# A change to a kernel

A Trainium2 kernel in Tile. Each change is traced through the code before it is run; then its result is given, and at the end why.

## The inputs

From the reference program:

~~~python
D_MODEL = 1024
BATCH = 1
SEQ = 512
DEPTH = 2
CHUNK = 64
Q_BLOCK = 128
ROPE_THETA = 10000.0
LN_EPS = 1e-5
RMS_EPS = 1e-6
A_HEADS = 8
A_HEAD_DIM = 64
IDX_HEADS = 4
IDX_DIM = 64
TOPK_MAX = 256
B_HEADS = 8
B_NOPE = 64
B_ROPE = 32
B_V = 64
B_Q_RANK = 384
B_KV_RANK = 256
C_HEADS = 16
C_HEAD_DIM = D_MODEL // C_HEADS
D_FF = 2816
CONV_WIDTH = 3
EVEN_IN_SIZES = (A_HEADS * A_HEAD_DIM, A_HEAD_DIM, A_HEAD_DIM, IDX_HEADS * IDX_DIM, IDX_DIM, IDX_HEADS, B_Q_RANK, B_KV_RANK, B_ROPE)
EVEN_IN_DIM = sum(EVEN_IN_SIZES)
EVEN_OUT_DIM = A_HEADS * A_HEAD_DIM + B_HEADS * B_V
N_EVEN = (DEPTH + 1) // 2
N_ODD = DEPTH // 2
DEEPNORM_ALPHA = (2 * DEPTH) ** 0.25
DEEPNORM_BETA = (8 * DEPTH) ** -0.25
kernel_name = 'hybrid_dsa_mla_stickbreak_convffn_deepnorm'
_drawn_inputs = setup_inputs
def setup_inputs(seed: int = 0) -> dict:
    key = jax.random.key(seed)
    ks = iter(jax.random.split(key, 23))
    D = D_MODEL
    def nrm(shape, scale):
        return jax.random.normal(next(ks), shape, jnp.float32) * scale
    x = nrm((BATCH, SEQ, D), 1.0)
    c = nrm((BATCH, D), 1.0)
    offsets = jax.random.randint(next(ks), (BATCH, 1), 0, 64, dtype=jnp.int32) * CHUNK
    positions = (offsets + jnp.arange(SEQ, dtype=jnp.int32)[None, :]).astype(jnp.int32)
    return {
        'x': x,
        'c': c,
        'positions': positions,
        'mod_w': nrm((DEPTH, D, 6 * D), 0.1 * D ** -0.5),
        'mod_b': nrm((DEPTH, 6 * D), 0.02),
        'ln_mix_g': 1.0 + nrm((DEPTH, D), 0.02),
        'ln_mix_b': nrm((DEPTH, D), 0.02),
        'ln_ffn_g': 1.0 + nrm((DEPTH, D), 0.02),
        'ln_ffn_b': nrm((DEPTH, D), 0.02),
        'ev_w_in': nrm((N_EVEN, D, EVEN_IN_DIM), D ** -0.5),
        'ev_idx_k_g': 1.0 + nrm((N_EVEN, IDX_DIM), 0.02),
        'ev_idx_k_b': nrm((N_EVEN, IDX_DIM), 0.02),
        'ev_q_norm_g': 1.0 + nrm((N_EVEN, B_Q_RANK), 0.02),
        'ev_kv_norm_g': 1.0 + nrm((N_EVEN, B_KV_RANK), 0.02),
        'ev_w_uq': nrm((N_EVEN, B_Q_RANK, B_HEADS * (B_NOPE + B_ROPE)), B_Q_RANK ** -0.5),
        'ev_w_ukv': nrm((N_EVEN, B_KV_RANK, B_HEADS * (B_NOPE + B_V)), B_KV_RANK ** -0.5),
        'ev_w_out': nrm((N_EVEN, EVEN_OUT_DIM, D), DEEPNORM_BETA * EVEN_OUT_DIM ** -0.5),
        'od_w_qkv': nrm((N_ODD, D, 3 * C_HEADS * C_HEAD_DIM), D ** -0.5),
        'od_w_out': nrm((N_ODD, C_HEADS * C_HEAD_DIM, D), DEEPNORM_BETA * (C_HEADS * C_HEAD_DIM) ** -0.5),
        'ffn_w_up': nrm((DEPTH, D, 2 * D_FF), D ** -0.5),
        'ffn_conv_w': nrm((DEPTH, CONV_WIDTH, D_FF), CONV_WIDTH ** -0.5),
        'ffn_conv_b': nrm((DEPTH, D_FF), 0.02),
        'ffn_w_down': nrm((DEPTH, D_FF, D), DEEPNORM_BETA * D_FF ** -0.5),
    }
def setup_inputs(seed=0):
    import zlib
    import numpy as np
    out = dict(_drawn_inputs(seed))
    spreads = {}
    factors = {'mod_b': 2.793,
     'ev_idx_k_g': 8.0,
     'ev_idx_k_b': 8.0,
     'ev_q_norm_g': 8.0,
     'ev_kv_norm_g': 8.0,
     'ffn_conv_b': 8.0}
    for name, (base, spread) in spreads.items():
        noise = np.random.default_rng([zlib.crc32(name.encode()), seed]).standard_normal(out[name].shape)
        drawn = base * np.exp(spread * noise) if base else spread * noise
        out[name] = __import__('jax').numpy.asarray(drawn.astype(out[name].dtype))
    for name, factor in factors.items():
        out[name] = (out[name] * factor).astype(out[name].dtype)
    return out
~~~

## The kernel

This version passes the check below. Parts that the changes do not touch are left out, as marked.

~~~python
import math
from contextlib import ExitStack
import numpy as np
import concourse.bass as bass
import concourse.tile as tile
from concourse import mybir
from concourse._compat import with_exitstack
from concourse.masks import make_identity
F32 = mybir.dt.float32
F32R = mybir.dt.float32r
BF16 = mybir.dt.bfloat16
I32 = mybir.dt.int32
AF = mybir.ActivationFunctionType
ALU = mybir.AluOpType
PSUM = bass.MemoryType.PSUM
P = 128
D = 1024
S = 512
NT = S // P
KD = D // P
FF = 2816
NF = FF // P
AH, IH, BH, CH = 8, 4, 8, 16
ROUNDS = min(256, S // 4) // 8
ALPHA = 4.0 ** 0.25
LN_EPS = 1e-5
RMS_EPS = 1e-6
BIG = 1.0e30
NEG = -1.0e38
MARK = -3.0e38
B_SCALE = 96.0 ** -0.5
TWO_PI_PARTS = []
_rest = 2.0 * math.pi
for _bits in (5, 14, 22):
    _part = math.floor(_rest * 2.0 ** _bits) / 2.0 ** _bits
    TWO_PI_PARTS.append(_part)
    _rest -= _part
TWO_PI_PARTS.append(float(np.float32(_rest)))
MAGIC = 1.5 * 2.0 ** 23
PI_IN = 3.1415925
@with_exitstack
def tile_trunk(ctx: ExitStack, tc: tile.TileContext, t: dict):
    nc = tc.nc
    sb = ctx.enter_context(tc.tile_pool(name="sb", bufs=1))
    ps = ctx.enter_context(tc.tile_pool(name="ps", bufs=1, space=PSUM))
    count = [0]
    BUFS = {
        "raw": 2, "whl": 3, "t2": 7, "row": 2, "gate": 1, "mraw": 2, "acc": 1,
        "h": 1, "xres": 4, "V": 5, "y": 8, "qk": 4, "sa": 5,
    }
    def tl(tag, shape, dt=F32):
        count[0] += 1
        return sb.tile(shape, dt, tag=tag, name=f"{tag}_{count[0]}", bufs=BUFS[tag])
    def const(name, shape, dt=F32):
        return sb.tile(shape, dt, tag=name, name=name, bufs=1)
    small_n = [0]
    def small(shape, dt=F32, tag="sm", bufs=16):
        count[0] += 1
        return sb.tile(shape, dt, tag=tag, name=f"{tag}_{count[0]}", bufs=bufs)
    def mm():
        count[0] += 1
        return ps.tile([P, S], F32, tag="mm", name=f"mm_{count[0]}", bufs=4)
    def at():
        count[0] += 1
        return ps.tile([P, S], F32, tag="at", name=f"at_{count[0]}", bufs=4)
    def f32(ap):
        return ap.bitcast(F32)
    def mm3(out, terms, start=True, stop=True):
        n = len(terms)
        for i, (lh, ll, rh, rl) in enumerate(terms):
            nc.tensor.matmul(out, lhsT=lh, rhs=rh, start=start and i == 0, stop=False)
            nc.tensor.matmul(out, lhsT=lh, rhs=rl, start=False, stop=False)
            nc.tensor.matmul(out, lhsT=ll, rhs=rh, start=False, stop=stop and i == n - 1)
    def sub(eng, out, a, b):
        eng.tensor_tensor(out, a, b, ALU.subtract)
    def split(out_hi, out_lo, src, lo_eng):
        nc.scalar.copy(out_hi, src)
        sub(lo_eng, out_lo, src, f32(out_hi))
    def load_w(src, cols, lo_eng, shape=None):
        raw = tl("raw", [P, D])
        dst = raw[:, :cols]
        if shape is not None:
            dst = dst.rearrange("p (a b) -> p a b", a=shape)
        nc.sync.dma_start(dst, src)
        w = tl("whl", [P, 2, D], F32R)
        split(w[:, 0, :cols], w[:, 1, :cols], raw[:, :cols], lo_eng)
        return w
    ident = const("ident", [P, P])
    make_identity(nc, ident)
    identb = const("identb", [P, P], BF16)
    nc.vector.tensor_copy(identb[:], ident[:])
    ones = const("ones", [P, P])
    nc.vector.memset(ones[:], 1.0)
    scr = tl("t2", [P, S])
    nc.gpsimd.memset(scr[:, 0:P], -1.0)
    nc.gpsimd.memset(scr[:, P:2 * P], -1.0)
    nc.gpsimd.affine_select(scr[:, P:2 * P], scr[:, P:2 * P], [[-1, P]], ALU.is_ge, 0.0, base=0, channel_multiplier=1)
    negs = const("negs", [P, 2, P], F32R)
    nc.scalar.copy(negs[:].rearrange("p a b -> p (a b)"), scr[:, 0:2 * P])
    negones = negs[:, 0, :]
    negtri = negs[:, 1, :]
    nc.gpsimd.memset(scr[:, 2 * P:3 * P], -BIG)
    nc.gpsimd.affine_select(scr[:, 2 * P:3 * P], scr[:, 2 * P:3 * P], [[-1, P]], ALU.is_ge, 0.0, base=0, channel_multiplier=1)
    strict = const("strict", [P, P], BF16)
    nc.vector.tensor_copy(strict[:], scr[:, 2 * P:3 * P])
    edge = const("edge", [1, 2, P], BF16)
    nc.vector.memset(edge[:], 0.0)
    nc.vector.memset(edge[:, 0, 0:64], 1.0)
    nc.vector.memset(edge[:, 1, 64:P], -BIG)
    nhalf = const("nhalf", [P, 8])
    nc.vector.memset(nhalf[:], -0.5)
    halfpi = const("halfpi", [P, 1])
    nc.vector.memset(halfpi[:], math.pi / 2)
    cT = const("cT", [P, KD])
    nc.sync.dma_start(cT[:], t["cT"])
    ca = const("ca", [P, KD])
    nc.scalar.activation(ca[:], cT[:], AF.Silu)
    mbT = const("mbT", [P, 12, KD])
    lnT = const("lnT", [P, 8, KD])
    convT = const("convT", [P, 2, NF, 4])
    sm_in = const("sm_in", [P, 16])
    A_col = [const(f"A{i}", [P, KD]) for i in range(4)]
    B_col = [const(f"B{i}", [P, KD]) for i in range(4)]
    h = tl("h", [P, KD, 2, S], F32R)
    first = [mm(), mm(), mm(), mm(), at(), at(), at()]
    cs = at()
    for k in range(KD):
        m0 = [tl("y", [P, 4, 256]) for _ in range(2)]
        for i in range(2):
            nc.sync.dma_start(m0[i][:], t["m0"][k, :, 4 * i:4 * i + 4, :])
        xk = tl("qk", [P, S])
        nc.sync.dma_start(xk[:], t["xT"][:, k, :])
        if k == 0:
            nc.scalar.dma_start(mbT[:], t["mbT"])
            nc.scalar.dma_start(sm_in[:], t["sm_in"])
        w = load_w(t["wina"][k], 896, nc.gpsimd)
        acc = tl("acc", [P, S])
        nc.vector.tensor_scalar(acc[:, :256], m0[0][:, 0, :], ca[:, 0:1], None, ALU.mult)
        for r in range(1, 8):
            nc.vector.scalar_tensor_tensor(acc[:, :256], m0[r // 4][:, r % 4, :], ca[:, r:r + 1], acc[:, :256], ALU.mult, ALU.add)
        for i in range(2):
            nc.tensor.matmul(cs[:, 2 * k + i:2 * k + i + 1], lhsT=acc[:, i * P:(i + 1) * P], rhs=ones[:, 0:1], start=True, stop=True)
        nc.vector.scalar_tensor_tensor(A_col[0][:, k:k + 1], cs[:, 2 * k + 1:2 * k + 2], 1.0, mbT[:, 1, k:k + 1], ALU.add, ALU.add)
        nc.vector.tensor_tensor(B_col[0][:, k:k + 1], cs[:, 2 * k:2 * k + 1], mbT[:, 0, k:k + 1], ALU.add)
        hk = tl("t2", [P, S])
        nc.vector.tensor_scalar(hk[:], xk[:], A_col[0][:, k:k + 1], B_col[0][:, k:k + 1], ALU.mult, ALU.add)
        split(h[:, k, 0, :], h[:, k, 1, :], hk[:], nc.vector)
        for n in range(7):
            c = slice(n * P, (n + 1) * P)
            mm3(first[n][:], [(w[:, 0, c], w[:, 1, c], h[:, k, 0, :], h[:, k, 1, :])], start=k == 0, stop=k == KD - 1)
    nc.scalar.dma_start(lnT[:], t["lnT"])
    nc.scalar.dma_start(convT[:], t["convT"])
# ... lines 153 to 157 left out
    for i in range(2):
        r = tl("t2", [P, S])
        n = tl("t2", [P, S])
        nc.vector.tensor_scalar(r[:], posf[:], sm_in[:, i:i + 1], None, ALU.mult)
        nc.vector.tensor_scalar(n[:], r[:], 1.0 / (2 * math.pi), MAGIC, ALU.mult, ALU.add)
        nc.vector.tensor_scalar(n[:], n[:], MAGIC, None, ALU.subtract)
        for part in TWO_PI_PARTS:
            nc.vector.scalar_tensor_tensor(r[:], n[:], -part, r[:], ALU.mult, ALU.add)
        nc.vector.tensor_scalar(r[:], r[:], PI_IN, -PI_IN, ALU.min, ALU.max)
        tab = tl("qk", [P, 2, S])
        nc.scalar.activation(tab[:, 1, :], r[:], AF.Sin)
        nc.scalar.activation(n[:], r[:], AF.Abs)
        nc.scalar.activation(tab[:, 0, :], n[:], AF.Sin, bias=halfpi[:], scale=-1.0)
        tabs.append(tab)
    def rope(x1, x2, tab, parts, add_eng):
        a, b, c, d = [tl("t2", [P, S]) for _ in range(4)]
        for lo, hi, tb in parts:
            rr = slice(lo, hi)
            nc.vector.tensor_tensor(a[rr, :], x1[rr, :], tb[rr, 0, :], ALU.mult)
            nc.vector.tensor_tensor(b[rr, :], x2[rr, :], tb[rr, 1, :], ALU.mult)
            nc.vector.tensor_tensor(c[rr, :], x2[rr, :], tb[rr, 0, :], ALU.mult)
            nc.vector.tensor_tensor(d[rr, :], x1[rr, :], tb[rr, 1, :], ALU.mult)
        top = parts[-1][1]
        add_eng.tensor_tensor(a[:top, :], a[:top, :], b[:top, :], ALU.subtract)
        add_eng.tensor_tensor(c[:top, :], c[:top, :], d[:top, :], ALU.add)
        return a, c
    def stack_heads(r1, r2, out, lo_eng, scale=1.0):
        for pr in range(2):
            nat = tl("t2", [P, S])
            for j in range(2):
                hd = 2 * pr + j
                nc.sync.dma_start(nat[64 * j:64 * j + 32, :], r1[32 * hd:32 * hd + 32, :])
                nc.sync.dma_start(nat[64 * j + 32:64 * j + 64, :], r2[32 * hd:32 * hd + 32, :])
            o = out[pr]
            if scale != 1.0:
                nc.gpsimd.tensor_scalar(nat[:], nat[:], scale, 0.0, ALU.mult, ALU.add)
            nc.scalar.copy(o[0:64, 0, :], nat[0:64, :])
            nc.scalar.copy(o[64:P, 1, :], nat[64:P, :])
            sub(lo_eng, o[64:P, 0, :], nat[0:64, :], f32(o[0:64, 0, :]))
            sub(lo_eng, o[0:64, 1, :], nat[64:P, :], f32(o[64:P, 1, :]))
    full64 = [(0, P, tabs[0])]
    r1, r2 = rope(first[0], first[1], None, full64, nc.vector)
    iq = [tl("sa", [P, 2, S], F32R) for _ in range(2)]
    stack_heads(r1, r2, iq, nc.vector)
    k12 = [tl("t2", [P, S]) for _ in range(2)]
    nc.scalar.copy(k12[0][:], first[2][:])
    nc.scalar.copy(k12[1][:], first[3][:])
    rk1, rk2 = rope(first[2], first[3], None, [(0, 64, tabs[0]), (64, P, tabs[1])], nc.gpsimd)
    va = tl("t2", [P, 2, NT, 64], F32R)
    iwt = const("iwt", [P, NT, IH])
    ikn = tl("t2", [P, NT, 2, 32])
    mv = small([P, NT, 2], tag="mv4", bufs=1)
    kts = []
    for tp in range(2):
        kt = at()
        kts.append(kt)
        for j in range(2):
            tt = 2 * tp + j
            for i in range(2):
                nc.tensor.transpose(kt[:, (2 * j + i) * P:(2 * j + i + 1) * P], k12[i][:, tt * P:(tt + 1) * P], ident[:])
            ktv = kt[:, 2 * j * P:(2 * j + 2) * P].rearrange("p (a b) -> p a b", a=2)
            st = small([P, 6], tag="st6", bufs=4)
            nc.vector.bn_stats(st[:], ktv[:, :, 0:32])
            nc.vector.bn_aggr(mv[:, tt, :], st[:])
    rs4 = small([P, NT], tag="rs4", bufs=2)
    nc.vector.tensor_scalar(rs4[:], mv[:, :, 1], LN_EPS, None, ALU.add)
    nc.gpsimd.tensor_tensor(rs4[:], rs4[:], nhalf[:, :NT], ALU.pow)
    ikt = [at(), at()]
    for tt in range(NT):
        ktv = kts[tt // 2][:, 2 * (tt % 2) * P:(2 * (tt % 2) + 2) * P].rearrange("p (a b) -> p a b", a=2)
        nc.vector.tensor_scalar(ikn[:, tt, :, :], ktv[:, :, 0:32], mv[:, tt, 0:1], rs4[:, tt:tt + 1], ALU.subtract, ALU.mult)
        for i in range(2):
            nc.tensor.transpose(ikt[i][0:32, tt * P:(tt + 1) * P], ikn[:, tt, i, :], ident[:])
        nc.scalar.copy(va[:, 0, tt, :].rearrange("p (a b) -> p a b", a=2), ktv[:, :, 96:P])
        sub(nc.vector, va[:, 1, tt, :].rearrange("p (a b) -> p a b", a=2), ktv[:, :, 96:P], f32(va[:, 0, tt, :]).rearrange("p (a b) -> p a b", a=2))
        nc.vector.tensor_scalar(iwt[:, tt, :], ktv[:, 0, 80:84], IH ** -0.5, None, ALU.mult)
    ikx = [tl("t2", [P, S]) for _ in range(2)]
    for i in range(2):
        nc.scalar.activation(ikx[i][0:32, :], ikt[i][0:32, :], AF.Identity, bias=sm_in[0:32, 4 + i:5 + i], scale=sm_in[0:32, 2 + i:3 + i])
    ri1, ri2 = rope(ikx[0], ikx[1], None, [(0, 32, tabs[0])], nc.vector)
    def dup_key(a, b):
        nat = tl("t2", [P, S])
        for i in range(2):
            nc.sync.dma_start(nat[64 * i:64 * i + 32, :], a)
            nc.sync.dma_start(nat[64 * i + 32:64 * i + 64, :], b)
        o = tl("qk", [P, 2, S], F32R)
        split(o[:, 0, :], o[:, 1, :], nat[:], nc.vector)
        return o
    ik = dup_key(ri1[0:32, :], ri2[0:32, :])
    def stacked_qk(out, st, hh, qs, key, n):
        hs = 64 * hh
        nc.tensor.matmul(out, lhsT=st[:, hh, qs], rhs=key[:, 0, :n], start=True, stop=False)
        nc.tensor.matmul(out, lhsT=st[hs:hs + 64, hh, qs], rhs=key[hs:hs + 64, 1, :n], start=False, stop=True)
    big_a = tl("row", [P, D])
    big_b = tl("row", [P, D])
    slots = {
        1: (big_a[:, 768:1024], big_b[:, 576:704]),
# ... lines 255 to 258 left out
    for b in range(1, NT):
        n = (b + 1) * P
        qs = slice(b * P, (b + 1) * P)
        score, mask = slots[b]
        mask = mask.bitcast(BF16)
        for hd in range(IH):
            s_ps = at()
            stacked_qk(s_ps[:, :n], iq[hd // 2], hd % 2, qs, ik, n)
            rel = tl("t2", [P, S])
            nc.scalar.activation(rel[:, :n], s_ps[:, :n], AF.Relu, scale=0.125)
            if hd == 0:
                nc.vector.tensor_scalar(score, rel[:, :n], iwt[:, b, 0:1], None, ALU.mult)
            else:
                nc.vector.scalar_tensor_tensor(score, rel[:, :n], iwt[:, b, hd:hd + 1], score, ALU.mult, ALU.add)
        nc.vector.memset(score[0:64, n - 64:n], NEG)
        for _ in range(ROUNDS):
            m8 = small([P, 8], tag="m8", bufs=4)
            nc.vector.max(m8[:], score)
            nc.vector.match_replace(score, m8[:], score, MARK)
        nc.vector.tensor_scalar(mask, score, MARK, -BIG, ALU.not_equal, ALU.mult)
        masks.append(mask)
    mask0 = const("mask0", [P, P], BF16)
    nc.vector.memset(mask0[:], 0.0)
# ... lines 282 to 285 left out
    krn = tl("t2", [P, S])
    nc.sync.dma_start(krn[64:80, :], rk1[64:80, :])
    nc.sync.dma_start(krn[80:96, :], rk2[64:80, :])
    split(kr[64:96, 0, :], kr[64:96, 1, :], krn[64:96, :], nc.gpsimd)
    qa = [tl("xres", [P, 2, S], F32R) for _ in range(4)]
    r1, r2 = rope(first[4], first[5], None, full64, nc.gpsimd)
    stack_heads(r1, r2, qa[0:2], nc.gpsimd, 0.125)
    def proj(src, lo_eng):
        w = load_w(src, D, lo_eng)
        o = mm()
        mm3(o[:], [(w[:, 0, k * P:(k + 1) * P], w[:, 1, k * P:(k + 1) * P], h[:, k, 0, :], h[:, k, 1, :]) for k in range(KD)])
        return o
    lat32 = [tl("y", [P, 2, S]) for _ in range(3)]
    lat = [lat32[i // 2][:, i % 2, :] for i in range(5)]
    nc.scalar.copy(lat[0], first[6][:])
    for i in range(1, 5):
        o = proj(t["winb"][i - 1], nc.gpsimd)
# ... lines 303 to 306 left out
    hb = tl("h", [P, KD, 2, S], F32R)
    def rms(idx, n_feat, g0):
        m = len(idx)
        sq = []
        col = at()
# ... lines 312 to 333 left out
    def ytile(k):
        if yT[k] is None:
            yT[k] = tl("y", [P, 2, S], F32R)
        return yT[k]
# ... lines 338 to 354 left out
    for r in (r1, r2):
# ... lines 356 to 358 left out
        rhl.append(x)
    def softmax_transpose(s_ps, n, b, mask):
        p = tl("t2", [P, S])
        nm = small([P, 1])
# ... lines 363 to 380 left out
        return pt
    def put_y(o, head):
        y = ytile(head // 2)
        lo = 64 * (head % 2)
        nc.scalar.copy(y[lo:lo + 64, 0, :], o[0:64, :])
        sub(nc.vector, y[lo:lo + 64, 1, :], o[0:64, :], f32(y[lo:lo + 64, 0, :]))
# ... lines 387 to 427 left out
        acc = tl("acc", [P, S])
        cols = slice(part * D + half * S, part * D + (half + 1) * S)
# ... lines 430 to 462 left out
    def mod_gate(i):
        l, sub_i = i // 2, i % 2
        g = tl("gate", [P, D])
        gates[i] = g
        for half in range(2):
            acc = mod_acc(l, 3 * sub_i + 2, half, True)
            o = at()
            nc.tensor.matmul(o[:], lhsT=ones[:], rhs=acc[:], start=True, stop=True)
            nc.scalar.activation(g[:, half * S:(half + 1) * S], o[:], AF.Identity, bias=ones[:, 0:1])
            yield
    def ln_rows(i, after=None):
        rows = []
        for what in range(2):
            r = tl("row", [P, D])
            if after is not None:
                nc.gpsimd.tensor_copy(r[0:1, 0:1], after)
            nc.sync.dma_start(r[:], t["ln"][2 * i + what:2 * i + what + 1, :].broadcast_to((P, D)))
            if i < 3:
                nc.gpsimd.tensor_scalar(r[:], r[:], ALPHA, 0.0, ALU.mult, ALU.add)
            rows.append(r)
        return rows
    def ln_tile(i, tt, pss, x_in, rows, hn, xres):
        g1 = gates[i]
        r = [tl("t2", [P, S]) for _ in range(2)]
        st = small([P, 2, 6], tag="st", bufs=4)
        for half in range(2):
            c = slice(half * S, (half + 1) * S)
            nc.vector.tensor_tensor(r[half][:], pss[half][:], g1[:, c], ALU.mult)
            if i == 0:
                nc.vector.scalar_tensor_tensor(r[half][:], x_in[:, c], ALPHA, r[half][:], ALU.mult, ALU.add)
            else:
                nc.vector.tensor_tensor(r[half][:], r[half][:], x_in[:, c], ALU.add)
            nc.vector.bn_stats(st[:, half, :], r[half][:])
        mvt = small([P, 2], tag="mv", bufs=4)
        nc.vector.bn_aggr(mvt[:], st[:])
        rs = small([P, 2], tag="rs", bufs=4)
        nc.vector.tensor_scalar(rs[:, 0:1], mvt[:, 1:2], LN_EPS, None, ALU.add)
        nc.gpsimd.tensor_tensor(rs[:, 0:1], rs[:, 0:1], nhalf[:, 0:1], ALU.pow)
        ts_ = slice(tt * P, (tt + 1) * P)
        for half in range(2):
            c = slice(half * S, (half + 1) * S)
            nc.vector.tensor_scalar(r[half][:], r[half][:], mvt[:, 0:1], rs[:, 0:1], ALU.subtract, ALU.mult)
            if i == 3:
                nc.vector.tensor_tensor(r[half][:], r[half][:], rows[0][:, c], ALU.mult)
                nc.vector.tensor_tensor(r[half][:], r[half][:], rows[1][:, c], ALU.add)
                nc.sync.dma_start(t["out"][0, ts_, c], r[half][:])
        if i == 3:
            return
        for half in range(2):
            tr = at()
            hf = tl("t2", [P, 4, P])
            for j in range(4):
                nc.tensor.transpose(tr[:, j * P:(j + 1) * P], r[half][:, j * P:(j + 1) * P], ident[:])
            for j in range(4):
                k = 4 * half + j
                a, b_ = A_col[i + 1][:, k:k + 1], B_col[i + 1][:, k:k + 1]
                if j % 2 == 0:
                    nc.vector.tensor_scalar(hf[:, j, :], tr[:, j * P:(j + 1) * P], a, b_, ALU.mult, ALU.add)
                else:
                    nc.scalar.activation(hf[:, j, :], tr[:, j * P:(j + 1) * P], AF.Identity, bias=b_, scale=a)
            ks = slice(4 * half, 4 * half + 4)
            split(hn[:, ks, 0, ts_], hn[:, ks, 1, ts_], hf[:], nc.vector)
        xn = tl("xres", [P, D])
        for half in range(2):
            c = slice(half * S, (half + 1) * S)
            nc.gpsimd.tensor_tensor(xn[:, c], r[half][:], rows[0][:, c], ALU.mult)
            nc.gpsimd.tensor_tensor(xn[:, c], xn[:, c], rows[1][:, c], ALU.add)
        xres[tt] = xn
    TAIL = 2
    def out_proj(i, src, acts, x_in, rows):
        nk = len(acts)
        hn = tl("h", [P, KD, 2, S], F32R) if i < 3 else None
        xres = [None] * NT
        for g in range(2):
            toks = (2 * g, 2 * g + 1)
            banks = {(tt, half): (mm() if g == 0 else at()) for tt in toks for half in range(2)}
            def step(k, w, tt):
                ts_ = slice(tt * P, (tt + 1) * P)
                for half in range(2):
                    c = slice(half * S, (half + 1) * S)
                    mm3(banks[tt, half][:], [(acts[k][:, 0, ts_], acts[k][:, 1, ts_], w[:, 0, c], w[:, 1, c])], start=k == 0, stop=k == nk - 1)
            ws = {}
            for k in range(nk):
                w = load_w(src[k * P:(k + 1) * P, :], D, nc.vector)
                if k < nk - TAIL:
                    for tt in toks:
                        step(k, w, tt)
                else:
                    ws[k] = w
            for tt in toks:
                for k, w in ws.items():
                    step(k, w, tt)
                ln_tile(i, tt, [banks[tt, half] for half in range(2)], x_in[tt], rows, hn, xres)
        return hn, xres
    def drain(gens):
        for g in gens:
            for _ in g:
                pass
    def chain(*gens):
        for g in gens:
            yield from g
    def ffn_up(l, h, filler):
        U_TAGS = ["sa"] * BUFS["sa"] + ["V"] * BUFS["V"] + ["qk"] * BUFS["qk"] + ["y"] * BUFS["y"]
        us = []
        for f in range(NF):
            banks = []
            for half in range(2):
                w = load_w(t["wup"][l, f, :, half, :], D, nc.vector)
                o = mm()
                sizes = [(0, 256), (256, 512)] if f < 2 else [(0, 512)]
                for lo, hi in sizes:
                    mm3(o[:, lo:hi], [(w[:, 0, k * P:(k + 1) * P], w[:, 1, k * P:(k + 1) * P], h[:, k, 0, lo:hi], h[:, k, 1, lo:hi]) for k in range(KD)])
                banks.append(o)
            a, g = banks
            x = tl("t2", [P, S])
            cf = convT[:, l, f, :]
            nc.scalar.activation(x[:], a[:], AF.Identity, bias=cf[:, 3:4], scale=cf[:, 2:3])
            nc.vector.scalar_tensor_tensor(x[:, 1:], a[:, :S - 1], cf[:, 1:2], x[:, 1:], ALU.mult, ALU.add)
            nc.vector.scalar_tensor_tensor(x[:, 2:], a[:, :S - 2], cf[:, 0:1], x[:, 2:], ALU.mult, ALU.add)
            nc.scalar.activation(x[:], x[:], AF.Silu)
            nc.vector.tensor_tensor(x[:], x[:], g[:], ALU.mult)
            u = tl(U_TAGS[f], [P, 2, S], F32R)
            split(u[:, 0, :], u[:, 1, :], x[:], nc.vector)
            us.append(u)
            next(filler, None)
        drain([filler])
        return us
    drain([mod_gate(0), mod_cols(1)])
    late = f32(yT[0][0:1, 0, 0:1])
    rows = ln_rows(0, late)
    x_in = []
    for tt in range(NT):
        x = tl("xres", [P, D])
        nc.gpsimd.tensor_copy(x[0:1, 0:1], late)
        nc.sync.dma_start(x[:], t["x"][0, tt * P:(tt + 1) * P, :])
        x_in.append(x)
    h, xres = out_proj(0, t["w_out0"], yT, x_in, rows)
    rows = ln_rows(1)
# ... lines 601 to 605 left out
    def stick_head(hd, KS, QD, QL):
# ... lines 607 to 612 left out
        for grp in groups:
            b = at()
            z.append(b)
            for gi, (j, c0) in enumerate(grp):
                n = S - j * P
                js = slice(j * P, (j + 1) * P)
                last = gi == len(grp) - 1
                nc.tensor.matmul(b[:, c0:c0 + n], lhsT=KS[:, hh, js], rhs=QD[:, hh, j * P:], start=gi == 0, stop=False, skip_group_check=True)
                nc.tensor.matmul(b[:, c0:c0 + n], lhsT=KS[hr, hh, js], rhs=QL[hr, j * P:], start=False, stop=False, skip_group_check=True)
                nc.tensor.matmul(b[:, c0:c0 + P], lhsT=identb[:], rhs=strict[:], start=False, stop=last, skip_group_check=True)
            n = sum(S - j * P for j, _ in grp)
            x = tl("t2", [P, S])
            nc.scalar.activation(x[:, :n], b[:, :n], AF.Abs)
            nc.scalar.activation(x[:, :n], x[:, :n], AF.Exp, scale=-1.0)
            nc.scalar.activation(x[:, :n], x[:, :n], AF.Ln, bias=ones[:, 0:1])
            nc.vector.scalar_tensor_tensor(x[:, :n], b[:, :n], 0.0, x[:, :n], ALU.max, ALU.add)
            s = tl("sa", [P, 2, S], F32R)
            nc.vector.tensor_copy(s[:, 0, :n], x[:, :n])
            sub(nc.gpsimd, s[:, 1, :n], x[:, :n], f32(s[:, 0, :n]))
            sp.append(s)
        sA, sB, sC = sp
        plan = [
            (2, [(negtri, sC, 0, 0, 256), (negones, sB, 384, 128, 128)]),
            (1, [(negtri, sB, 0, 0, 384), (negones, sC, 0, 128, 256), (negones, sB, 384, 256, 128), (negtri, sB, 384, 384, 128)]),
            (0, [(negtri, sA, 0, 0, 512), (negones, sB, 0, 128, 384), (negones, sC, 0, 256, 256), (negones, sB, 384, 384, 128)]),
        ]
        av = [None] * 3
        for gi, ops in plan:
            b = z[gi]
            for oi, (mat, src, s0, d0, n) in enumerate(ops):
                for part in range(2):
                    nc.tensor.matmul(b[:, d0:d0 + n], lhsT=mat, rhs=src[:, part, s0:s0 + n], start=False, stop=oi == len(ops) - 1 and part == 1, skip_group_check=True)
            n = sum(S - j * P for j, _ in groups[gi])
            x = tl("t2", [P, S])
            nc.scalar.activation(x[:, :n], b[:, :n], AF.Exp)
# ... lines 648 to 650 left out
            av[gi] = a
        o = mm()
        vc = slice((hd % 8) * 64, (hd % 8) * 64 + 64)
        srcs = [(0, av[0], 0), (1, av[1], 0), (2, av[2], 0), (3, av[1], 384)]
        for j, a, c0 in srcs:
            n = S - j * P
            mm3(o[0:64, j * P:], [(vt[j][:, 0, vc], vt[j][:, 1, vc], a[:, 0, c0:c0 + n], a[:, 1, c0:c0 + n])], start=j == 0, stop=j == 3)
        put_y(o, hd)
    vt = None
    for half in range(2):
        cols = slice(2 * D + half * S, 2 * D + (half + 1) * S)
        vw = []
        for kp in range(4):
            raw_src = t["wqkv"][kp * 256:(kp + 1) * 256, cols].rearrange("(a p) c -> p a c", p=P)
            raw = tl("raw", [P, D])
            nc.sync.dma_start(raw[:].rearrange("p (a c) -> p a c", a=2), raw_src)
            w = [tl("y" if half else "y", [P, 2, S], F32R) for _ in range(2)]
            for a in range(2):
                split(w[a][:, 0, :], w[a][:, 1, :], raw[:, a * S:(a + 1) * S], nc.vector)
                vw.append(w[a])
        vt_new = []
        for tt in range(NT):
            ts_ = slice(tt * P, (tt + 1) * P)
            o = mm()
            mm3(o[:], [(h[:, k, 0, ts_], h[:, k, 1, ts_], vw[k][:, 0, :], vw[k][:, 1, :]) for k in range(KD)])
            v = tl("V", [P, 2, S], F32R)
            split(v[:, 0, :], v[:, 1, :], o[:], nc.vector)
            vt_new.append(v)
        vt = vt_new
        for pr in range(4 * half, 4 * half + 4):
            kp_ = proj(t["wqk"][8 + pr], nc.gpsimd)
            qp = proj(t["wqk"][pr], nc.gpsimd)
            KS = tl("qk", [P, 2, S], F32R)
            nc.scalar.copy(KS[0:64, 0, :], kp_[0:64, :])
            nc.scalar.copy(KS[64:P, 1, :], kp_[64:P, :])
            sub(nc.vector, KS[64:P, 0, :], kp_[0:64, :], f32(KS[0:64, 0, :]))
            sub(nc.vector, KS[0:64, 1, :], kp_[64:P, :], f32(KS[64:P, 1, :]))
            QD = tl("qk", [P, 2, S], F32R)
            for lo in (0, 64):
                nc.scalar.mul(QD[lo:lo + 64, 0, :], qp[0:64, :], 0.125)
                nc.scalar.mul(QD[lo:lo + 64, 1, :], qp[64:P, :], 0.125)
            QL = tl("t2", [P, S], F32R)
            for lo, hh in ((0, 0), (64, 1)):
                nc.vector.scalar_tensor_tensor(QL[lo:lo + 64, :], qp[lo:lo + 64, :], 0.125, f32(QD[lo:lo + 64, hh, :]), ALU.mult, ALU.subtract)
            for hh in range(2):
                stick_head(2 * pr + hh, KS, QD, QL)
            next(filler, None)
    drain([filler])
    h, xres = out_proj(2, t["w_out1"], yT, xres, rows)
    rows = ln_rows(3)
    us = ffn_up(1, h, mod_gate(3))
    out_proj(3, t["wdown"][1], us, xres, rows)
def lay_out(x, c, positions, mod_w, mod_b, ln_mix_g, ln_mix_b, ln_ffn_g, ln_ffn_b,
            ev_w_in, ev_idx_k_g, ev_idx_k_b, ev_q_norm_g, ev_kv_norm_g, ev_w_uq, ev_w_ukv, ev_w_out,
            od_w_qkv, od_w_out, ffn_w_up, ffn_conv_w, ffn_conv_b, ffn_w_down):
    cont = np.ascontiguousarray
    a = {}
    x = np.asarray(x)
    a["x"] = x
    a["xT"] = cont(x[0].T.reshape(KD, P, S).transpose(1, 0, 2))
    a["cT"] = cont(np.asarray(c).reshape(KD, P).T)
    a["pos"] = np.asarray(positions)
    mw = np.asarray(mod_w)
    a["mod_w"] = mw
    a["mod_b"] = np.asarray(mod_b)
    a["m0"] = cont(mw[0, :, :2 * D].reshape(KD, P, 2, KD, P).transpose(3, 1, 0, 2, 4).reshape(KD, P, KD, 256))
    a["mbT"] = cont(a["mod_b"].reshape(12, KD, P).transpose(2, 0, 1))
    ln = np.stack([np.asarray(v)[l] for l in range(2) for v in (ln_mix_g, ln_mix_b, ln_ffn_g, ln_ffn_b)])
    a["ln"] = cont(ln)
    a["lnT"] = cont(ln.reshape(8, KD, P).transpose(2, 0, 1))
    cw = np.concatenate([np.asarray(ffn_conv_w), np.asarray(ffn_conv_b)[:, None, :]], axis=1)
    a["convT"] = cont(cw.reshape(2, 4, NF, P).transpose(3, 0, 2, 1))
    inv64 = (10000.0 ** (-np.arange(0, 64, 2) / 64)).astype(np.float32)
    inv32 = (10000.0 ** (-np.arange(0, 32, 2) / 32)).astype(np.float32)
    sm = np.zeros((P, 16), np.float32)
    sm[:, 0] = np.tile(inv64, 4)
    sm[:, 1] = np.tile(inv32, 8)
    g, b = np.asarray(ev_idx_k_g)[0], np.asarray(ev_idx_k_b)[0]
    sm[:32, 2], sm[:32, 3] = g[:32], g[32:]
    sm[:32, 4], sm[:32, 5] = b[:32], b[32:]
    sm[:, 8:11] = np.asarray(ev_q_norm_g)[0].reshape(3, P).T
    sm[:, 11:13] = np.asarray(ev_kv_norm_g)[0].reshape(2, P).T
    a["sm_in"] = sm
    w = np.asarray(ev_w_in)[0]
    sizes = (512, 64, 64, 256, 64, 4, 384, 256, 32)
    ofs = np.concatenate([[0], np.cumsum(sizes)])
    qa, ka, va, iq, ik, iw, cq, ckv, kr = [w[:, ofs[i]:ofs[i + 1]] for i in range(9)]
    z = lambda n: np.zeros((D, n), np.float32)
    half = lambda m, n, i: m.reshape(D, n, 2, 32)[:, :, i].reshape(D, n * 32)
    qa4 = [qa[:, :256], qa[:, 256:]]
    k1 = np.concatenate([ik[:, :32], ka[:, :32], kr[:, :16], iw, z(12), va[:, :32]], axis=1)
    k2 = np.concatenate([ik[:, 32:], ka[:, 32:], kr[:, 16:], z(16), va[:, 32:]], axis=1)
    wina = np.concatenate([half(iq, 4, 0), half(iq, 4, 1), k1, k2, half(qa4[0], 4, 0), half(qa4[0], 4, 1), cq[:, :P]], axis=1)
    a["wina"] = cont(wina.reshape(KD, P, 896))
    tiles = lambda m, kd: cont(m.reshape(kd, P, m.shape[1] // P, P).transpose(2, 1, 0, 3).reshape(m.shape[1] // P, P, kd * P))
    a["winb"] = tiles(np.concatenate([cq[:, P:], ckv, half(qa4[1], 4, 0), half(qa4[1], 4, 1)], axis=1), KD)
    uq = np.asarray(ev_w_uq)[0].reshape(384, 8, 96)
    uqc = np.concatenate([uq[:, :, :64].reshape(384, 512), uq[:, :, 64:80].reshape(384, P), uq[:, :, 80:].reshape(384, P)], axis=1)
    a["wuq"] = tiles(uqc, 3)
    ukv = np.asarray(ev_w_ukv)[0].reshape(256, 8, 128)
    a["wuk"] = tiles(cont(ukv[:, :, :64].reshape(256, 512)), 2)
    a["wv"] = cont(ukv[:, :, 64:].reshape(2, P, 512).transpose(1, 0, 2).reshape(P, 1024))
    a["w_out0"] = np.asarray(ev_w_out)[0]
    a["w_out1"] = np.asarray(od_w_out)[0]
    qkv = np.asarray(od_w_qkv)[0]
    a["wqkv"] = qkv
    a["wqk"] = tiles(qkv[:, :2 * D], KD)
    up = np.asarray(ffn_w_up).reshape(2, KD, P, 2, NF, P)
    a["wup"] = cont(up.transpose(0, 4, 2, 3, 1, 5).reshape(2, NF, P, 2, D))
    a["wdown"] = np.asarray(ffn_w_down)
    return a
def kernel(**inputs):
    import concourse.bacc as _bacc
    from concourse.bass_utils import run_bass_kernel_spmd as _run
    nc = _bacc.Bacc("TRN2", target_bir_lowering=False, num_devices=1)
    arrays, aps = {}, {}
    for name, a in lay_out(**inputs).items():
        arrays[f"in_{name}_dram"] = a
        aps[name] = nc.dram_tensor(f"in_{name}_dram", a.shape, mybir.dt.from_np(a.dtype), kind="ExternalInput").ap()
    aps["out"] = nc.dram_tensor("out_0_dram", (1, S, D), F32, kind="ExternalOutput").ap()
    with tile.TileContext(nc) as tc:
        tile_trunk(tc, aps)
    r = _run(nc, [arrays], core_ids=[0])
    return r.results[0]["out_0_dram"]
~~~

## The check

Each version is built for the chip and then run in the instruction-level simulator with its race detector on. The run must end, and the outputs must be finite and agree with the reference within bounds. A version can fail by a data race, a semaphore race, a deadlock, NaN or inf, wrong values, a read of memory that it has not written, or a refusal by the build. The simulator fills memory that was never written with NaN and refuses most reads of bytes that still belong to an earlier tile. Tile gives a tile its slot at its first write; tiles of one tag take their slots in the order in which the code first writes them, while other ready work may be reordered; a deadlock over slots is found when the kernel is built. The race detector takes semaphore waits and drains, with what follows from them, as order. Queue order serves between TensorE's matmuls and transposes, except in the row-tile case below; on another engine it does not order a compute instruction's write after an earlier compute instruction's read, whatever the distance. It also counts as data races, when nothing orders them, two engines on one PSUM bank and 32-partition quadrant, reads included; two matmuls from different row tiles of one tiling mode into one bank and quadrant; and two Pool instructions in which different Q7 cores both read or both write the same 16 partitions, the cores being counted from each operand's start partition. A wait on an engine's compute instruction covers its earlier compute instructions. Most reads of SBUF or PSUM bytes last written under another tensor's name are refused, padding included.

## Change 1, to the kernel above

~~~diff
--- before.py
+++ after.py
@@ -1,3 +1,4 @@
+import heapq
 import math
 from contextlib import ExitStack
 import numpy as np
@@ -38,11 +39,253 @@
 TWO_PI_PARTS.append(float(np.float32(_rest)))
 MAGIC = 1.5 * 2.0 ** 23
 PI_IN = 3.1415925
+DEBUG = {}
+ENGINES = ("tensor", "vector", "scalar", "gpsimd", "sync")
+WRITES = ("out", "accum_out")
+DMA_RATE = 330.0
+HOP = 70.0
+class Op:
+    __slots__ = ("eng", "fn", "args", "kw", "prio", "reads", "writes", "deps", "succ", "need", "cost",
+                 "nbytes", "start", "end", "tiles", "opens", "idx", "ready")
+class Plan:
+    def __init__(self, nc):
+        self.nc = nc
+        self.ops = []
+        self.tiles = {}
+        self.bias = 0.0
+        for e in ENGINES:
+            setattr(self, e, _Engine(self, e))
+    def tile(self, pool, shape, dt, tag, name, bufs):
+        ap = pool.tile(shape, dt, tag=tag, name=name, bufs=bufs)
+        free = 1
+        for s in shape[1:]:
+            free *= s
+        nbytes = free * mybir.dt.size(dt)
+        self.tiles[ap.tensor.name] = {"tag": tag, "bufs": bufs, "bytes": nbytes, "ops": 0, "log": [],
+                                      "psum": pool is self.psum, "first": None}
+        return ap
+    def region(self, ap, t):
+        size = mybir.dt.size(ap.dtype)
+        dims = list(ap.ap)
+        row = t["bytes"]
+        gran = max(4, row // 512)
+        p0, pn = ap.start_partition(), dims[0][1]
+        off = (ap.offset * size) % row
+        starts = [off]
+        dims = [d for d in dims[1:] if d[1] > 1]
+        run = size
+        while dims and dims[-1][0] * size <= run:
+            run = max(run, dims[-1][0] * size * dims[-1][1])
+            dims.pop()
+        for step, n in dims:
+            starts = [s + i * step * size for s in starts for i in range(n)] if len(starts) * n <= 64 else starts
+            if len(starts) * n > 64 and n > 1:
+                run += step * size * (n - 1)
+        mask = 0
+        for s in starts:
+            a, b = s // gran, (s + run - 1) // gran
+            mask |= ((1 << (b - a + 1)) - 1) << a
+        out = 0
+        for q in range(p0 // 16, (p0 + pn + 15) // 16):
+            out |= mask << (512 * q)
+        return out
+    def record(self, eng, fn, args, kw):
+        op = Op()
+        op.eng, op.fn, op.args, op.kw = eng, fn, args, kw
+        op.idx = len(self.ops)
+        op.prio = op.idx + self.bias
+        op.deps = set()
+        op.succ = []
+        op.tiles = set()
+        op.opens = []
+        acc = []
+        for i, a in list(enumerate(args)) + list(kw.items()):
+            if not isinstance(a, bass.AP):
+                continue
+            t = self.tiles.get(a.tensor.name)
+            if t is None:
+                continue
+            write = i == 0 or i in WRITES
+            r = self.region(a, t)
+            if write and fn == "matmul" and kw.get("start"):
+                r = (1 << 4096) - 1
+            acc.append((a.tensor.name, t, r, write))
+        for name, t, r, write in acc:
+            for j, jr, jw in t["log"]:
+                if (write or jw) and (r & jr):
+                    op.deps.add(j)
+        for name, t, r, write in acc:
+            if write:
+                t["log"] = [(j, jr, jw) for j, jr, jw in t["log"] if jr & ~r]
+            t["log"].append((op.idx, r, write))
+            if name not in op.tiles:
+                op.tiles.add(name)
+                t["ops"] += 1
+            if t["first"] is None:
+                t["first"] = op.idx
+                op.opens.append(name)
+        op.deps.discard(op.idx)
+        op.cost = self.price(op)
+        self.ops.append(op)
+        return op
+    def price(self, op):
+        a, kw, fn = op.args, op.kw, op.fn
+        out = a[0] if a else kw["out"]
+        op.nbytes = 0
+        n = 1
+        for _, c in list(out.ap)[1:]:
+            n *= c
+        srcs = [x for x in list(a[1:]) + list(kw.values()) if isinstance(x, bass.AP)]
+        size = lambda x: math.prod(c for _, c in list(x.ap)[1:])
+        psum = lambda x: self.tiles.get(x.tensor.name, {}).get("psum", False)
+        if fn == "dma_start":
+            op.nbytes = n * list(out.ap)[0][1] * mybir.dt.size(out.dtype)
+            return 60.0 if op.eng == "sync" else 100.0
+        if op.eng == "tensor":
+            if fn == "transpose":
+                return 107.0
+            lhs, rhs = kw["lhsT"], kw["rhs"]
+            cols = size(rhs)
+            if lhs.dtype == F32:
+                return max(4 * cols * 0.4167, 220.0)
+            if lhs.dtype == BF16:
+                return max(cols * 0.4167, 56.0)
+            return max(cols * 0.4167, size(lhs) * 0.835)
+        if op.eng == "scalar":
+            c = 0.833 * n + (50.0 if psum(srcs[0]) else 92.0)
+            small = sum(1 for x in srcs[1:] if size(x) == 1)
+            return c + 93.0 * small + (93.0 if kw.get("accum_out") is not None else 0.0)
+        if op.eng == "vector":
+            if fn in ("max", "match_replace", "bn_stats", "tensor_reduce", "bn_aggr"):
+                n = max(size(srcs[-1] if fn != "tensor_reduce" else srcs[0]), n)
+                return 65.0 + 1.04 * n
+            if fn == "reciprocal":
+                return 65.0 + 8.3 * n
+            if fn in ("tensor_scalar", "tensor_copy", "memset") and not any(psum(x) for x in srcs):
+                return 65.0 + 0.52 * n
+            return 65.0 + 1.04 * n
+        if fn == "tensor_tensor":
+            return 100.0 + (160.0 if op.args[3] == ALU.pow else 2.42) * n
+        return 100.0 + 1.15 * n
+    def schedule(self):
+        ops = self.ops
+        for op in ops:
+            op.need = len(op.deps)
+            for d in op.deps:
+                ops[d].succ.append(op.idx)
+            op.ready = 0.0
+        fifo, free = {}, {}
+        for op in ops:
+            for name in op.opens:
+                t = self.tiles[name]
+                fifo.setdefault(t["tag"], []).append(name)
+                free.setdefault(t["tag"], [0.0] * t["bufs"])
+        head = {g: 0 for g in fifo}
+        left = {n: t["ops"] for n, t in self.tiles.items()}
+        last = {n: 0.0 for n in self.tiles}
+        waiting = {}
+        pend = {e: [] for e in ENGINES}
+        avail = {e: [] for e in ENGINES}
+        clock = {e: 0.0 for e in ENGINES}
+        dma_free = [0.0]
+        def offer(i):
+            op = ops[i]
+            for name in op.opens:
+                g = self.tiles[name]["tag"]
+                if fifo[g][head[g]] != name or not free[g]:
+                    waiting[name] = i
+                    return
+            for name in op.opens:
+                g = self.tiles[name]["tag"]
+                op.ready = max(op.ready, free[g].pop(0))
+                head[g] += 1
+            opened = op.opens
+            op.opens = []
+            heapq.heappush(pend[op.eng], (op.ready, i))
+            for name in opened:
+                g = self.tiles[name]["tag"]
+                if head[g] < len(fifo[g]) and free[g]:
+                    j = waiting.pop(fifo[g][head[g]], None)
+                    if j is not None:
+                        offer(j)
+        for op in ops:
+            if op.need == 0:
+                offer(op.idx)
+        order = []
+        done = 0
+        while done < len(ops):
+            best = None
+            for e in ENGINES:
+                while pend[e] and pend[e][0][0] <= clock[e]:
+                    _, i = heapq.heappop(pend[e])
+                    heapq.heappush(avail[e], (ops[i].prio, i))
+                if avail[e]:
+                    at = clock[e]
+                elif pend[e]:
+                    at = pend[e][0][0]
+                else:
+                    continue
+                if best is None or at < best[0]:
+                    best = (at, e)
+            assert best is not None, "no operation can run"
+            at, e = best
+            clock[e] = max(clock[e], at)
+            while pend[e] and pend[e][0][0] <= clock[e]:
+                _, i = heapq.heappop(pend[e])
+                heapq.heappush(avail[e], (ops[i].prio, i))
+            _, i = heapq.heappop(avail[e])
+            op = ops[i]
+            op.start = clock[e]
+            clock[e] += op.cost
+            if op.nbytes:
+                begin = max(op.start + 1300.0, dma_free[0])
+                dma_free[0] = begin + op.nbytes / DMA_RATE
+                op.end = dma_free[0] + 700.0
+                clock[e] = op.start + (600.0 if e == "sync" else 1000.0)
+            else:
+                op.end = clock[e]
+            order.append(i)
+            done += 1
+            for j in op.succ:
+                s = ops[j]
+                hop = 0.0 if s.eng == e and not op.nbytes else HOP
+                s.ready = max(s.ready, op.end + hop)
+                s.need -= 1
+                if s.need == 0:
+                    offer(j)
+            for name in op.tiles:
+                left[name] -= 1
+                last[name] = max(last[name], op.end)
+                if left[name] == 0:
+                    g = self.tiles[name]["tag"]
+                    free[g].append(last[name] + HOP)
+                    free[g].sort()
+                    if head[g] < len(fifo[g]):
+                        j = waiting.pop(fifo[g][head[g]], None)
+                        if j is not None:
+                            offer(j)
+        self.length = max(op.end for op in ops)
+        return sorted(order, key=lambda i: (ops[i].start, i))
+    def emit(self):
+        out = []
+        for i in self.schedule():
+            op = self.ops[i]
+            ins = getattr(getattr(self.nc, op.eng), op.fn)(*op.args, **op.kw)
+            out.append((op, getattr(getattr(ins, "ins", None), "name", None)))
+        return out
+class _Engine:
+    def __init__(self, plan, eng):
+        self.plan, self.eng = plan, eng
+    def __getattr__(self, fn):
+        def call(*args, **kw):
+            return self.plan.record(self.eng, fn, args, kw)
+        return call
 @with_exitstack
 def tile_trunk(ctx: ExitStack, tc: tile.TileContext, t: dict):
-    nc = tc.nc
+    nc = Plan(tc.nc)
     sb = ctx.enter_context(tc.tile_pool(name="sb", bufs=1))
     ps = ctx.enter_context(tc.tile_pool(name="ps", bufs=1, space=PSUM))
+    nc.psum = ps
     count = [0]
     BUFS = {
         "raw": 2, "whl": 3, "t2": 7, "row": 2, "gate": 1, "mraw": 2, "acc": 1,
@@ -50,19 +293,19 @@
     }
     def tl(tag, shape, dt=F32):
         count[0] += 1
-        return sb.tile(shape, dt, tag=tag, name=f"{tag}_{count[0]}", bufs=BUFS[tag])
+        return nc.tile(sb, shape, dt, tag, f"{tag}_{count[0]}", BUFS[tag])
     def const(name, shape, dt=F32):
-        return sb.tile(shape, dt, tag=name, name=name, bufs=1)
+        return nc.tile(sb, shape, dt, name, name, 1)
     small_n = [0]
     def small(shape, dt=F32, tag="sm", bufs=16):
         count[0] += 1
-        return sb.tile(shape, dt, tag=tag, name=f"{tag}_{count[0]}", bufs=bufs)
+        return nc.tile(sb, shape, dt, tag, f"{tag}_{count[0]}", bufs)
     def mm():
         count[0] += 1
-        return ps.tile([P, S], F32, tag="mm", name=f"mm_{count[0]}", bufs=4)
+        return nc.tile(ps, [P, S], F32, "mm", f"mm_{count[0]}", 4)
     def at():
         count[0] += 1
-        return ps.tile([P, S], F32, tag="at", name=f"at_{count[0]}", bufs=4)
+        return nc.tile(ps, [P, S], F32, "at", f"at_{count[0]}", 4)
     def f32(ap):
         return ap.bitcast(F32)
     def mm3(out, terms, start=True, stop=True):
@@ -86,7 +329,7 @@
         split(w[:, 0, :cols], w[:, 1, :cols], raw[:, :cols], lo_eng)
         return w
     ident = const("ident", [P, P])
-    make_identity(nc, ident)
+    make_identity(tc.nc, ident)
     identb = const("identb", [P, P], BF16)
     nc.vector.tensor_copy(identb[:], ident[:])
     ones = const("ones", [P, P])
@@ -700,6 +943,8 @@
     rows = ln_rows(3)
     us = ffn_up(1, h, mod_gate(3))
     out_proj(3, t["wdown"][1], us, xres, rows)
+    with tc.manual_schedule():
+        DEBUG["plan"], DEBUG["out"] = nc, nc.emit()
 def lay_out(x, c, positions, mod_w, mod_b, ln_mix_g, ln_mix_b, ln_ffn_g, ln_ffn_b,
             ev_w_in, ev_idx_k_g, ev_idx_k_b, ev_q_norm_g, ev_kv_norm_g, ev_w_uq, ev_w_ukv, ev_w_out,
             od_w_qkv, od_w_out, ffn_w_up, ffn_conv_w, ffn_conv_b, ffn_w_down):
~~~

### Trace

1. Hunks.
- Hunk 1 imports `heapq`.
- Hunk 2 adds `Plan`, `Op` and `_Engine`: calls are recorded, dependencies computed from byte masks, then the calls list-scheduled and replayed.
- Hunk 2 also sets `nc = Plan(tc.nc)` and `nc.psum = ps`.
- Hunk 3 routes `tl`, `const`, `small`, `mm`, `at` through `nc.tile`, with the same pool, tag, shape and `bufs`.
- Hunk 4 calls `make_identity(tc.nc, ident)` directly.
- Hunk 5 replays everything under `tc.manual_schedule()`.
No operand, engine, shape or semaphore line changes. The emitted order does, and the emitted order defines the dataflow.

2. Does `region` fit a row into 512 bits? `gran = max(4, row // 512)`. `t2` and PSUM: 2048 B / 4 = 512. `raw`, `row`, `y`: 4096 / 8 = 512. `whl`: 8192 / 16 = 512. `h`: 32768 / 64 = 512. `convT`: 704 / 4 = 176. `st6`: 24 / 4 = 6. Eight 16-partition groups give 4096 bits, equal to `(1 << 4096) - 1`. No printed shape spills into the next group.

3. Can a mask be too small?
- `h[:, 3, 1, :]`: offset (3·1024 + 512)·4 = 14336 B, run 2048, bits 224–255.
- `hn[:, ks, 0, ts_]`, half 1, tt 3: dims (1024, 4), (1, 128). The run becomes 512 B. Four starts are made; the re-test gives 4·4 = 16 ≤ 64, so nothing is added. First start (4096 + 384)·4 = 17920 B, bits 280–287. Exact.
- `ktv[:, :, 96:P]`: two starts 512 B apart, run 128 B. Exact.
- `nat[64 * j + 32:64 * j + 64, :]`, j = 1: `% row` removes a partition part of the offset; groups 6–7.
- `mask.bitcast(BF16)`: offset and `size` both follow the bf16 view; 256 elements × 2 B = the 512 B of `big_b[:, 576:704]`.
Rounding is outward everywhere, so masks err only towards extra edges.

4. Is every write seen as a write? `write = i == 0 or i in WRITES`. The printed calls put the output first: `max(m8[:], score)`, `match_replace(score, m8[:], score, MARK)`, `bn_stats(st[:], ...)`, `bn_aggr`, `dma_start(dst, src)`, `transpose`. In-place calls log a write and a read. `rms`, `softmax_transpose`, `mod_acc`, `mod_cols` and parts of `stick_head` are left out; their call forms cannot be checked.

5. Does pruning drop an edge? `if jr & ~r` removes only entries wholly covered by the new write, which has just taken them as `deps`. In `ln_rows`, the copy to `r[0:1, 0:1]` is pruned by the DMA into `r[:]`; the DMA depends on it and the later scale depends on the DMA. The order survives transitively. DRAM is not tracked, but the printed lines only read inputs and write disjoint blocks `t["out"][0, ts_, c]`.

6. PSUM written-bits under reordering. The Trainium skill, "PSUM — Partial Sum Buffer", states that a first matmul clears the bits of the whole bank on its quadrants, so a second start inside an open group loses the partial sum. The line `if write and fn == "matmul" and kw.get("start"): r = (1 << 4096) - 1` makes each start a barrier on its tile.
- `ffn_up`, f = 0 and 1: the start on `o[:, 256:512]` follows all 24 matmuls on `o[:, 0:256]`.
- `stick_head`, the group holding j = 1 and j = 3: the matmul at c0 = 384 has `start=False`, overlaps the full mask, so it follows the start and overwrites cleared columns. The `plan` matmuls overlap the `Abs` and `max` reads of `b` and follow them.
- `cs`, k = 0 to 7: each start follows the earlier reads of `cs`.
- `first[n]`, `banks[tt, half]`: one group per tile, chained write-after-write.
- Transposes into `kt`, `ikt`, `tr` may swap among themselves; they write disjoint columns, and no printed matmul accumulates in those tiles.
Every group keeps its internal order.

7. Does the final sort respect the edges? `s.ready = max(s.ready, op.end + hop)`, and every printed cost is positive (least 56), so a successor starts strictly later. For a DMA `op.end` is at least start + 2000. `sorted(... (ops[i].start, i))` is therefore topological.

8. Slots in the emitted order. A tile takes `free[g].pop(0)` in `offer`, and its first op has `ready` at least `last[name] + HOP` of the releasing tile. All users of the old tile are thus emitted earlier, and live tiles of a tag never exceed `bufs`. `head[g]` advances at offer time, so two tiles of a tag may be first written in swapped order; each holds its own counted slot, so the count stands.

9. Can `assert best is not None` fire? The tightest place is `at`, 4 slots.
- After the k loop: `first[4..6]` and `cs`. `cs` frees; `kts[0]` opens.
- `kts[1]` needs another slot. `nc.scalar.copy(lat[0], first[6][:])` depends only on `first[6]` and a `y` slot; the `m0` tiles ahead in that tag are released. It frees `first[6]`.
- `ikt[0]`, `ikt[1]` wait. The `ikn`, `va` and `iwt` ops finish `kts[0]` and `kts[1]` without touching `ikt`. `t2` then holds `rk1`, `rk2`, `ikn`, `va`; `k12` is released after the transposes. Four of 7.
- Both `ikt` open, `ikx` and the next rope follow: `rk1`, `rk2`, `va`, two `ikx` make 5, leaving two slots for `a`, `b`. `a` and `b` are written from `ikx[0]`, `ikx[1]`; `c` and `d` need them too. `add_eng` subtracts `b` from `a`, freeing `b` for `c`; `c` is the last reader of `ikx[1]`, which frees a slot for `d`.
A waiter is re-offered both when `head[g]` advances and when a slot is released, so no wake-up is lost.

10. `ident`. `make_identity` is traced before `emit()`, so its writes, under the name `ident`, precede the first read `tensor_copy(identb[:], ident[:])`. In `Plan` that copy opens both one-slot tags at once.

11. New neighbours per engine. `Plan` gives no edge between two PSUM readers, such as `nc.scalar.copy(k12[0][:], first[2][:])` and the VectorE rope reads of `first[2]`. All calls are replayed on `self.nc` inside the `TileContext`, whose hooks place the waits and serialise same-bank pairs of engines. The K = 64 matmuls in `stacked_qk` and `stick_head` use one row tile per PSUM tile (`hs`, `hr`), so rows 0 and 64 do not meet within one PSUM tile. What `manual_schedule` does beyond fixing order the Trainium skill does not say.

12. `price` on printed calls: matmuls pass `lhsT=`, `rhs=` as keywords; `sub` and the Pool `tensor_tensor` calls have four positional arguments for `op.args[3]`; ScalarE compute calls have a source, and DMAs return earlier. Space is unchanged.

13. Weighing. No fault follows from the printed lines. The riskiest new access is a starting matmul moved into an open group of its bank, closed by `r = (1 << 4096) - 1`. Possible but unshown: an unseen call with a second, untracked output (stale read or wrong values), then a refusal or race tied to `manual_schedule`. The version is expected to pass.

Verdict before the run: it passes the check (chance of passing: 76 in 100).

### Result

The version deadlocked.

~~~text
DeadlockException: Deadlock detected!
Tile t2_104_191 (needed by I-2802, InstTensorTensor from kernel.py::273) is waiting for a slot of tag 't2' of pool 'sb' (bufs=7); all of that tag's slots are held by t2_101_188, t2_102_189, t2_103_190, t2_183_271, t2_186_274, t2_85_171, t2_89_175.
If the tiles on a line above must be live at the same time, raise bufs= for their tag or give some of them another tag.
  line 1016, in kernel: with tile.TileContext(nc) as tc:
~~~

## Trying a fix

`t2_104_191` waits for a slot while seven others hold tag `t2`. Counting `count[0]`, with likely two tiles in lines 153 to 157, makes 104 `b` of the `ikx` rope, 85 `rk1`, 89 `va` and 101 to 103 `ikx` and `a`; 183 and 186 are likely the later key's `nat` and `krn`. `record` puts `opens` only on a tile's first operation, and `offer` gates only that. The DMA `krn[80:96, :]` from `rk2` shares no bytes with the opening DMA `krn[64:80, :]`, so no edge holds it: it is replayed first and takes a slot that `schedule` never counted. `rk2` is gone while `rk1` stays, which fits. Every access must follow its tile's opener. An edge in `record` does this for split DMAs, transposes and half-tile writes of every tag.

~~~diff
--- before.py
+++ after.py
@@ -125,4 +125,6 @@
                 t["first"] = op.idx
                 op.opens.append(name)
+            else:
+                op.deps.add(t["first"])
         op.deps.discard(op.idx)
         op.cost = self.price(op)
~~~

Each later access depends on the operation that reserved the slot, so Tile's first write is the counted one and at most `bufs` tiles are live. The edges point to lower indices, and a tile touched twice by its opener is covered by `op.deps.discard(op.idx)`. The lowest unfinished operation can always run if program order fits the slots. The remaining risk is a race, likeliest between reordered Pool instructions, or a left-out call's untracked access, which the deadlock hid. Chance of passing: 70 in 100.

The patched version passed the check.

The run confirms that edges to each tile's opener remove the deadlock, not which tiles 183 and 186 are, a guess at left-out lines; the patched version was not run on a chip. The patch cures the fault but, in `Plan`'s model, makes disjoint writes wait for the opener's end. "Every access must follow its tile's opener" is too strong: the slot grant suffices, and `offer` could gate on it if it also passed on the time at which the slot comes free. "never counted" should read: not yet counted.

## Why change 1 failed

The rule comes from the check: Tile gives a slot at the first write it sees, which after replay is the first emitted write. A plan that counts slots therefore has to gate every access that could be emitted first, not only the first recorded one. Before the change Tile first wrote the tiles of one tag in code order, so the later tiles opened after the rope's. Raising `bufs`, as the message suggests, would leave the miscount (not run).

On a chip. The build stops while the instructions are being ordered, so no program exists and nothing reaches a chip.

The trace in hindsight. Step 8 went wrong: "live tiles of a tag never exceed `bufs`". It assumed that the first recorded access to a tile is also the first emitted. The trace held the evidence: step 3 found the `nat` masks exact per partition group, and step 6 noted that transposes "may swap among themselves", yet neither was tied to slot grants.

Step 9 counted the right rope ("make 5, leaving two slots"), but only in `Plan`'s model. If the count of left-out tiles is right, `rk2` is not among the holders, so Tile had three slots left; `a`, `krn` and a `nat` took them, and `b` found none.

Step 7's "least 56" is false: in `stick_head` the `mm3` into `o[0:64, j * P:]` for j = 3 has 128 columns and a 64-column `lhsT`, which `price` puts at 64 · 0.835 = 53.44. The cost is still positive, so the conclusion about the sort stands. Step 6's "Every group keeps its internal order" is too wide: in the group holding j = 1 and j = 3, once the start has run, the matmuls on columns 0 to 383 and those from 384 share no bytes, so `record` leaves them unordered. That is harmless, since each still follows the start and the sums in each set of columns are chained. Step 13's "No fault follows from the printed lines" rested on step 8 and falls with it. No second fault showed: the patched version passed.

To carry over. When a change reorders instructions under its own slot model, check that every access to a tile waits for the slot grant, not only the first recorded one. Test it on tiles filled by several writes to disjoint regions, and count slots in emitted order.
